# A change to a kernel

A Trainium2 kernel in raw Bass. Each change is traced through the code before it is run; then its result is given, and at the end why.

## The inputs

From the reference program:

~~~python
D_MODEL = 1024
BATCH = 1
SEQ = 256
DEPTH = 2
CONV_DIM = 512
CONV_WIDTH = 3
NSA_HEADS = 8
NSA_GROUPS = 2
HEADS_PER_GROUP = NSA_HEADS // NSA_GROUPS
HEAD_DIM = 64
ROT_DIM = HEAD_DIM // 4
ROPE_THETA = 500000.0
CMP_BLOCK = 32
CMP_STRIDE = 16
CMP_HIDDEN = 256
SLC_BLOCK = 64
N_SELECT = 16
WINDOW = 512
MEM_LEN = 256
MEM_HEADS = 4
MEM_HEAD_DIM = 128
D_FF = 2816
Q_BLOCK = 128
EPS = 1e-6
NEG = -1e30
BIG = 1e30
SPLIT_SIZES = (CONV_DIM, CONV_DIM, CONV_DIM, NSA_HEADS * HEAD_DIM, 6 * NSA_GROUPS * HEAD_DIM, 3 * NSA_HEADS, MEM_HEADS * MEM_HEAD_DIM, 3 * D_MODEL)
MIX_IN = 3 * CONV_DIM + NSA_HEADS * HEAD_DIM + 6 * NSA_GROUPS * HEAD_DIM + 3 * NSA_HEADS + MEM_HEADS * MEM_HEAD_DIM + 3 * D_MODEL
RMS_EPS = 1e-6
SSD_HEAD_DIM = 64
SSD_D_INNER = D_MODEL
SSD_HEADS = SSD_D_INNER // SSD_HEAD_DIM
SSD_GROUPS = 4
SSD_D_STATE = 128
SSD_CONV = 4
SSD_CHUNK = 256
SSD_CONV_DIM = SSD_D_INNER + 2 * SSD_GROUPS * SSD_D_STATE
DIL_HEAD_DIM = 64
DIL_HEADS_PER_GROUP = 8
def setup_inputs(seed=0):
    out = dict(first_inputs(seed))
    for name, value in second_inputs(seed + 1).items():
        if name != "x":
            out[name + "_2"] = value
    return out
def setup_inputs(seed=0):
    import zlib
    import numpy as np
    out = dict(_drawn_inputs(seed))
    spreads = {}
    factors = {'mem_norm': 6.194,
     'cmp_pos_k': 8.0,
     'cmp_k_b1': 31.362,
     'cmp_v_b1': 8.0,
     'even_conv_b_2': 8.0,
     'even_ssd_norm_w_2': 2.826,
     'even_q_norm_2': 8.0,
     'even_k_norm_2': 8.0,
     'odd_norm_w_2': 8.0,
     'odd_q_norm_2': 8.0,
     'odd_k_norm_2': 8.0}
    for name, (base, spread) in spreads.items():
        noise = np.random.default_rng([zlib.crc32(name.encode()), seed]).standard_normal(out[name].shape)
        drawn = base * np.exp(spread * noise) if base else spread * noise
        out[name] = jnp.asarray(drawn.astype(out[name].dtype))
    for name, factor in factors.items():
        out[name] = (out[name] * factor).astype(out[name].dtype)
    return out
~~~

## The kernel

This version passes the check below. Parts that the changes do not touch are left out, as marked.

~~~python
from contextlib import ExitStack
import concourse.bass as bass
import numpy as np
from concourse import mybir
F32 = mybir.dt.float32
F32R = mybir.dt.float32r
I32 = mybir.dt.int32
ALU = mybir.AluOpType
ACT = mybir.ActivationFunctionType
AX = mybir.AxisListType
P = 128
SEQ, NT = 256, 2
D, KD = 1024, 8
# ... lines 14 to 23 left out
SSD_H, DIL_H, MOBA_H = 16, 24, 16
# ... lines 25 to 79 left out
def even_order():
# ... lines 81 to 88 left out
    return order + tiles("eg", range(4)) + block(8)
EVEN_ORDER = even_order()
EVEN_AT = {name: n for n, name in enumerate(EVEN_ORDER)}
# ... lines 92 to 98 left out
Q_TURNS, K_TURNS = ((0,), (1, 2), (3,), (4, 5)), ((6,), (7, 8), (9,), (10, 11))
# ... lines 100 to 117 left out
    kind, at = place(u)
# ... lines 119 to 129 left out
def occupants(units, used, before):
    turn = {u: n for n, u in enumerate(used)}
    last = {place(u): n - len(before) for n, u in enumerate(before) if place(u)[0] == "ring"}
    free_at = []
    for u in units:
        if place(u) not in last:
            held = held_before(u)
            last[place(u)] = turn[units[units.index(u - place(u)[1]) - 1] if held is None else held]
        free_at.append(max(last[place(u)] + 1, 1 - HIGHS))
        last[place(u)] = turn[u]
# ... lines 140 to 142 left out
BANKS = {"G": 2, "T": 2, "Y": 4}
FIRST_BANK = {"G": 0, "T": 2, "Y": 4}
# ... lines 145 to 151 left out
EVEN_UNITS = [("dil", h, 0) for h in range(8)]
ODD_UNITS = [("moba", p, 0) for p in range(MOBA_H // 2)]
Y_STEPS = (7, 8, 10, 12)
LAG = {"mix": 2, "dil": 2, "moba": 1}
SCORE_BUFFERS = 3
BRANCHES = {"nsa": 2, "mem": 1, "dil": 3, "moba": 2}
# ... lines 158 to 162 left out
class Jobs:
    def __init__(self):
        self.turn = dict.fromkeys(BANKS, 0)
        self.count = [0] * 8
        self.number = {}
    def add(self, ring, *name):
        at = FIRST_BANK[ring] + self.turn[ring] % BANKS[ring]
        self.turn[ring] += 1
        self.put(at, *name)
# ... lines 172 to 174 left out
    def norm(self, name):
        for i in range(NT):
            for half in range(2):
                self.add("T", "norm", name, i, half)
# ... lines 179 to 181 left out
    def attention(self, tag, units):
        lag, outputs = LAG[tag], 0
        for s in range(len(units) + lag + 1):
# ... lines 185 to 190 left out
            if 0 <= s - lag < len(units):
                for b in range(BRANCHES[units[s - lag][0]]):
                    self.add("T", "PT", tag, s - lag, b)
# ... lines 194 to 199 left out
    def ffn(self, f):
        self.norm(("ffn", f))
        for i in range(NT if f else 0):
            self.add("T", "gT", i)
# ... lines 204 to 208 left out
def layer_jobs():
# ... lines 210 to 217 left out
    for kind, at in MIX_TILES:
        j.add("G", kind, at)
    for kind, at in ROPED:
        j.add("T", "rot", kind, at)
# ... lines 222 to 227 left out
    for name in (("hidT", 0), ("hidT", 1), ("cmp_kv",), ("cmp_S", 0), ("cmp_S", 1), ("cmp_PT",)):
        j.add("T", *name)
# ... lines 230 to 235 left out
    assert all(j.turn[r] % BANKS[r] == 0 for r in BANKS), j.turn
    return j
def tail_jobs():
# ... lines 239 to 242 left out
    for c in range(11):
        for i in range(NT):
            if c != 8:
                j.add("Y", "eb", c, i)
    for i in range(NT):
        j.add("T", "dt", i)
# ... lines 249 to 259 stand in the diff
    for i in range(NT):
        j.put(2 + i, "eb", 8, i)
    for n in range(8):
        j.add("G", "decay", n)
    j.attention("dil", EVEN_UNITS)
    for n in range(4):
        j.add("T", "yT", n)
# ... lines 267 to 271 left out
    for n in range(8):
        j.add("T", "qkT", "moba", n)
    for s in range(MOBA_H // 2):
        for b in range(2):
            j.add("G", "S", "moba", s, b)
            j.add("T", "PT", "moba", s, b)
# ... lines 278 to 284 left out
CONST = {
    "ident": P, "inv": 1, "causal": 384, "dil0": 384, "dil1": 384, "dil2": 384, "reach": 384,
    "cmp_add": 2 * NCMP, "cmp_one": 2 * NCMP, "upto": P, "ones": P, "rotate": P,
# ... lines 288 to 293 left out
PARAM2 = {
    "ge": KD, "go": KD, "gssd": KD, "cw": 64, "cb": 16, "dtb": SSD_H, "alog": SSD_H, "dskip": SSD_H,
# ... lines 296 to 299 left out
    at, found = 0, {}
# ... lines 301 to 304 left out
def build(nc, weights, par, par2, const, posts, x_in, mem_in, pos_in, out):
    ctx = ExitStack()
    with ctx:
        def sb(name, shape, dt=F32):
            return ctx.enter_context(nc.sbuf_tensor(name, shape, dt))
        def sem(name):
            return ctx.enter_context(nc.semaphore(name))
        def bc(ap, axis, n):
            shape = list(ap.shape)
            shape.insert(axis, n)
            return ap.unsqueeze(axis).broadcast_to(shape)
        psum = ctx.enter_context(nc.psum_tensor("psum", [P, 8, 512], F32))
        full = [sem(f"full{b}") for b in range(8)]
        free = [sem(f"free{b}") for b in range(8)]
        lay = [0]
        class Job:
            def __init__(self, *name, plus=0):
                part = FRONT if name in FRONT.number else LAYER if name in LAYER.number else TAIL
                self.at, n = part.number[name]
                self.bank = psum[:, self.at, :]
                layers_done = DEPTH if part is TAIL else lay[0]
                before = 0 if part is FRONT else layers_done * LAYER.count[self.at] + FRONT.count[self.at]
                self.round = before + n + plus
                self.full, self.free = full[self.at], free[self.at]
            def wait_empty(self, eng):
                eng.wait_ge(self.free, self.round + 1)
            def wait_full(self, eng):
                eng.wait_ge(self.full, self.round + 1)
            def wait_emptied(self, eng):
                eng.wait_ge(self.free, self.round + 2)
# ... lines 335 to 365 left out
        def high_part(eng, u, it=0):
# ... lines 367 to 369 left out
            eng.activation(unit.high, unit.raw, ACT.Copy).then_inc(h_ready, 1)
        def low_part(eng, u, it=0):
            unit = Split(u, it)
            eng.wait_ge(h_ready, unit.count)
            eng.tensor_tensor(unit.low, unit.raw, unit.high.bitcast(F32), ALU.subtract).then_inc(l_ready, 1)
        def parts_made(f, t, it=0):
            return lay[0] * (2 * FT - NT) + it * SLOTS + (f * (FT - NT) + t + 1)
        def input_low(eng, k, i, half):
            eng.wait_ge(nH_ready, 4 * (k - 1) + (2 * i + half + 1))
            ks = slice(4 * half, 4 * half + 4)
            eng.tensor_tensor(hL[:, i, ks, :], h_whole[:, i, ks, :], hH[:, i, ks, :].bitcast(F32), ALU.subtract)\
# ... lines 381 to 395 left out
        REGION = 22656
        region, region_r = two_names("region", [P, REGION])
# ... lines 398 to 404 left out
        def C(name):
            return cst[:, cst_at[name][0]:cst_at[name][1]]
# ... lines 407 to 410 left out
        ident = C("ident")
# ... lines 412 to 426 left out
        class Space:
            def __init__(self, ap, size):
                self.ap, self.size, self.at = ap, size, 0
            def take(self, *shape):
                n = int(np.prod(shape))
                a, self.at = self.at, self.at + n
                assert self.at <= self.size, self.at
                names = "abcd"[:len(shape)]
                return self.ap[:, a:a + n].rearrange(
                    f"p ({' '.join(names)}) -> p {' '.join(names)}", **dict(zip(names, shape)))
        r1 = Space(region[:, :], REGION)
        sg = r1.take(KD * 3, SEQ)
        memT = r1.take(KD, SEQ)
        cos_angle, sin_angle = r1.take(SEQ), r1.take(SEQ)
        at_y = r1.at
        yconvT, ynsaT, ymemT = r1.take(CF, SEQ), r1.take(4, SEQ), r1.take(4, SEQ)
        hmT = region[:, r1.at - 8 * SEQ:r1.at].rearrange("p (k t) -> p k t", k=KD)
        at_q = r1.at
        ropes = r1.take(2, 6, SEQ)
        rope_in, rope_out = ropes[:, 0], ropes[:, 1]
        mergedT = ropes.rearrange("p a b t -> p (a b) t")[:, 0:KD, :]
        hv, vtok = r1.take(2, 2, 4, 32), r1.take(NT, 2 * P)
        at_mk = r1.at
        mkT, mv = r1.take(4, SEQ), r1.take(NT, 512)
        at_g = r1.at
        qmT = r1.take(4, SEQ)
        Pc, PcT = r1.take(NT, NHEAD, 32), r1.take(2, SEQ)
        vc, cstat = r1.take(2, HD), r1.take(4, NT * NHEAD)
        cs, hk = r1.take(NT, NHEAD, NCMP), r1.take(2, 2 * NCMP)
        gate, kcT = r1.take(NT, 24), r1.take(2, NCMP)
# ... lines 457 to 460 left out
        usb, cu, cacc = s1.take(2, SEQ), s1.take(2, SEQ + 2), s1.take(2, SEQ)
        cosT, sinT = s1.take(SEQ), s1.take(SEQ)
        s2 = Space(PTflat, 2304)
        rt = s2.take(2, 2, SEQ)
        flat = s2.take(2, 16, 2, NCMP)
        r2 = Space(region[:, :], REGION)
        first_highs = r2.take(12, SEQ)
        even_mixedT = r2.take(12, SEQ)
        QK = r2.take(2, NT, DIL_H * HD)
        V = r2.take(NT, DIL_H * HD)
# ... lines 471 to 479 stand in the diff
        xp, cv = s3.take(2, SEQ + 3), s3.take(2, SEQ)
        r3 = Space(QK.rearrange("p a b c -> p (a b c)"), 2 * NT * DIL_H * HD)
        odd_mixedT = r3.take(12, SEQ)
        cbm = Sflat[:, 0:4 * 384].rearrange("p (g t) -> p g t", g=4)
        ebuf = PTflat[:, 0:4 * 384].rearrange("p (u h t) -> p u h t", u=2, h=2)
        square, turning = PTflat[:, 0:DIL_H * HD], PTflat[:, DIL_H * HD:DIL_H * HD + 4 * DIL_H * ROT]
# ... lines 486 to 490 left out
        H_ring = region_r[:, 0:HIGHS * UNIT]
# ... lines 492 to 498 left out
        gate_highs = [region_r[:, at_h:at_h + UNIT], region_r[:, at_h + UNIT:at_h + 2 * UNIT],
                      act_r[:, :, :, :].rearrange("p a b t -> p (a b t)"),
                      region_r[:, at_q:at_q + UNIT]]
        cmp_highs = [gpost_r[:, 0, :]]
        flat_parts = region_r[:, at_y + CF * SEQ:at_y + CF * SEQ + 2 * 16 * 4 * NCMP]\
# ... lines 504 to 507 left out
        mergedL = tiles_of(region_r[:, at_q:at_q + KD * SEQ], KD)
        out_highs = [gate_highs[0], gate_highs[1], gate_highs[2]]
        out_highs += [region_r[:, at_y + n * UNIT:at_y + (n + 1) * UNIT] for n in range(3)]
        out_highs += [region_r[:, at_mk + n * UNIT:at_mk + (n + 1) * UNIT] for n in range(2)]
        held_highs = [region_r[:, a:a + UNIT] for a in (at_h, at_h + UNIT, at_mk)]
        held_lows = [region_r[:, a:a + UNIT] for a in (at_mk + UNIT, at_y, at_q)]
        g_late = region_r[:, at_q + 6 * SEQ:at_q + 12 * SEQ].rearrange("p (t h c) -> p t h c", t=3, h=2)
        at_qk, at_yt, at_xtok = 24 * SEQ, 17408, 19456
        evenH = tiles_of(region_r[:, at_qk:at_qk + 12 * SEQ], 12)
        evenL = tiles_of(region_r[:, 12 * SEQ:24 * SEQ], 12)
        even_highs = [region_r[:, at_xtok:at_xtok + UNIT], region_r[:, at_xtok + UNIT:at_xtok + 2 * UNIT],
                      hH_buffer[:, 0:UNIT], hH_buffer[:, UNIT:2 * UNIT], None, None, None,
                      region_r[:, at_yt:at_yt + UNIT], region_r[:, at_yt + UNIT:at_yt + 2 * UNIT]]
        even_highs += [region_r[:, at_qk + n * UNIT:at_qk + (n + 1) * UNIT] for n in (3, 4, 5)]
        oddH = tiles_of(gpost_r[:, :, :].rearrange("p s n -> p (s n)"), KD)
        oddL = tiles_of(region_r[:, at_qk:at_qk + KD * SEQ], KD)
        odd_highs = [region_r[:, at_qk + n * UNIT:at_qk + (n + 1) * UNIT] for n in (3, 4, 5, 2)]
        yH = region_r[:, at_mk:at_mk + 12 * SEQ].rearrange("p (k t) -> p k t", k=12)
        yL = region_r[:, at_y:at_y + 12 * SEQ].rearrange("p (k t) -> p k t", k=12)
# ... lines 527 to 530 left out
        g_parts = region_r[:, at_g:at_g + 4 * SEQ].rearrange("p (h c t) -> p h c t", h=2, c=2)
# ... lines 532 to 559 left out
        cmp_sub, cmp_exp, cmp_p = sem("cmp_sub"), sem("cmp_exp"), sem("cmp_p")
        mx_ready = sem("mx_ready")
        exp_done = sem("exp_done")
        slc_read = sem("slc_read")
        p_ready = sem("p_ready")
        merged = sem("merged")
# ... lines 566 to 571 stand in the diff
        og_ready = sem("og_ready")
        gains_ready, z_ready = sem("gains_ready"), sem("z_ready")
        stored = sem("stored")
        class Own:
            def __init__(self, eng, counted, per_layer):
                self.eng, self.sem, self.per_layer = eng, counted, per_layer
# ... lines 578 to 603 left out
        def unit_base(tag):
            return {"mix": lay[0] * len(MIX_UNITS), "dil": DEPTH * len(MIX_UNITS),
                    "moba": DEPTH * len(MIX_UNITS) + len(EVEN_UNITS)}[tag]
        def prob_tiles(kind, s, b):
# ... lines 608 to 610 left out
            elif kind == "dil":
# ... lines 612 to 615 left out
        def scores_of(kind, s):
            n = s % SCORE_BUFFERS
            if kind == "dil":
# ... lines 619 to 628 left out
        def probs_of(kind, s):
            if kind == "mem":
                return [((0, SEQ), 0), ((SEQ, 2 * SEQ), 1)]
            if kind == "dil":
# ... lines 633 to 682 left out
        def _(pe):
            lay[0] = 0
            used = []
            def mm(bank, lhsT, rhs, start, stop, signal=None):
                ins = pe.matmul(bank, lhsT, rhs, start=start, stop=stop)
                if signal is not None:
                    ins.then_inc(signal, 1)
                elif used:
                    ins.then_inc(used.pop(0), 1)
            def turn(bank, tile, signal=None):
                ins = pe.transpose(bank, tile, ident)
                if signal is not None:
                    ins.then_inc(signal, 1)
                elif used:
                    ins.then_inc(used.pop(0), 1)
# ... lines 698 to 704 left out
            def norm(name, k, tiles=range(NT)):
                for i in tiles:
                    for half in range(2):
# ... lines 708 to 710 left out
                        for kk in range(4):
                            f = 4 * half + kk
                            turn(job.bank[:, kk * P:(kk + 1) * P], xs[:, i, f * P:(f + 1) * P],
# ... lines 714 to 716 left out
            def feature_tile(job, w, rhs, k=KD):
                job.wait_empty(pe)
                for kk in range(k):
                    mm(job.bank[:, 0:SEQ], w[:, kk * P:(kk + 1) * P], rhs[:, kk, :],
# ... lines 721 to 724 left out
            def products(out, lhs, rhs, start, stop, signal=None):
                pairs = ((0, 0), (0, 1), (1, 0))
                for n, (a, b) in enumerate(pairs):
                    mm(out, lhs[a], rhs[b], start and n == 0, stop and n == 2, signal if n == 2 else None)
            def four_rows(job, i, k, first, unit_at, done=lambda kk: None, between=None):
# ... lines 730 to 735 left out
                for kk in fours:
# ... lines 737 to 739 left out
                    mm(job.bank, hH[:, i, kk, :], weights(unit.high, kk), kk == 0, False)
                pe.wait_ge(nL_ready[i], 2 * (k - 1) + first // 4 + 1)
                for kk in fours:
                    mm(job.bank, hL[:, i, kk, :], weights(Split(unit_at(kk // 2)).high, kk), False, False)
                if between is not None:
                    between()
                for kk in fours:
# ... lines 747 to 749 left out
                    mm(job.bank, hH[:, i, kk, :], weights(unit.low, kk), False, kk == KD - 1,
# ... lines 751 to 778 left out
            def ffn(f, k):
# ... lines 780 to 820 left out
                both = [Job("ff", f, i) for i in range(NT)]
# ... lines 822 to 828 left out
                def turned(i):
                    both[i].wait_emptied(pe)
# ... lines 831 to 1011 left out
            def mixer(k):
# ... lines 1013 to 1107 left out
                for i in range(NT):
                    job = Job("cmp_S", i)
                    job.wait_empty(pe)
                    for a in range(4):
                        at = a * 2 * NCMP
                        mm(job.bank[:, at:at + 2 * NCMP], rope_in[:, a, i * P:(i + 1) * P],
# ... lines 1114 to 1116 left out
                def compressed_turned():
# ... lines 1118 to 1120 left out
                    for g in range(2):
                        for i in range(NT):
                            turn(job.bank[:, g * SEQ + i * P:g * SEQ + (i + 1) * P],
# ... lines 1124 to 1209 left out
            def heads_turned(tag, some, tiles):
                for n in some:
                    qk, f = divmod(2 * n, tiles)
                    job = Job("qkT", tag, n)
                    job.wait_empty(pe)
                    base = 4 if tag == "moba" else 0
                    pe.wait_ge(qk_ready, base + 2 * qk + 2)
                    for t in range(2):
                        for i in range(NT):
                            turn(job.bank[:, t * SEQ + i * P:t * SEQ + (i + 1) * P],
                                 QK[:, qk, i, (f + t) * P:(f + t + 1) * P], job.full if t and i else None)
# ... lines 1221 to 1230 left out
            def even_unit(*name):
                return U_EVEN + EVEN_AT[name]
# ... lines 1233 to 1237 left out
            def even_block(c, weave=lambda j: None):
                token_block("eb", c, even_unit("eb", c, 0), last_even, weave)
# ... lines 1240 to 1249 left out
            even_block(1)
            for t in range(5, 10):
                even_tile("xbc", t)
            even_block(2)
# ... lines 1254 to 1257 left out
            for i in range(NT):
                job = Job("dt", i)
                job.wait_empty(pe)
                for kk in range(KD):
                    products(job.bank[:, 0:SSD_H], [h[:, i, kk, :] for h in (hH, hL)],
                             [w[:, kk * SSD_H:(kk + 1) * SSD_H] for w in (unit.high, unit.low)],
                             kk == 0, kk == KD - 1, job.full if kk == KD - 1 else None)
            unit_used(even_unit("dt"), last_even)
            even_block(3)
            pe.wait_ge(conv_act, 16)
            for n in range(4):
# ... lines 1269 to 1271 left out
                for kk in range(4):
                    turn(job.bank[:, kk * P:(kk + 1) * P], xbcT[:, 4 * half + kk, i * P:(i + 1) * P],
                         job.full if kk == 3 else None)
            def state_products(some):
                for g in some:
                    job = Job("cb", g)
                    job.wait_empty(pe)
                    b_, c_ = xbcT[:, 8 + g, :], xbcT[:, 12 + g, :]
                    mm(job.bank[:, 0:SEQ], b_[:, 0:P], c_, True, True)
                    mm(job.bank[:, SEQ:3 * P], b_[:, P:SEQ], c_[:, P:SEQ], True, True, job.full)
            even_block(4)
            state_products((0, 1))
            even_block(5)
            state_products((2, 3))
# ... lines 1286 to 1305 stand in the diff
                pe.wait_ge(l_ready, unit.count)
                for i in range(NT):
                    job = Job("eb", 8, i)
                    if kk == 0:
                        job.wait_empty(pe)
                    products(job.bank, [h[:, i, kk, :] for h in (hH, hL)],
                             [w[:, kk % 2 * 512:(kk % 2 + 1) * 512] for w in (unit.high, unit.low)],
# ... lines 1313 to 1315 left out
            even_tile("eg", 0)
            job.wait_emptied(pe)
            pe.wait_ge(xdt_ready, 1)
            outs = [Job("scan", j) for j in range(4)]
            for n in range(9):
                if n < 8:
                    job = Job("decay", n)
# ... lines 1323 to 1330 stand in the diff
                    last_rows(n - 3)
                if n >= 1:
                    pe.wait_ge(decay_done, n)
                    for hh in range(2):
                        h = 2 * (n - 1) + hh
                        e, cols = ebuf[:, (n - 1) % 2, hh, :], slice(h % 8 * HD, (h % 8 + 1) * HD)
# ... lines 1337 to 1341 left out
                        mm(j0.bank[:, cols], e[:, 0:P], xdt[:, 0, h * HD:(h + 1) * HD], True, True,
                           j0.full if last else None)
                        mm(j1.bank[:, cols], e[:, P:2 * P], xdt[:, 0, h * HD:(h + 1) * HD], True, False)
                        mm(j1.bank[:, cols], e[:, 2 * P:3 * P], xdt[:, 1, h * HD:(h + 1) * HD], False, True,
                           j1.full if last else None)
            all_emptied(pe, [("qkT", "dil", n) for n in range(12)])
            def head_tile(qk, tile, half):
                return QK[half * HD:(half + 1) * HD, qk, :, tile * P:(tile + 1) * P]
            attention("dil", EVEN_UNITS,
# ... lines 1351 to 1355 left out
            def states_turned(i):
                for half in range(2):
                    job = Job("yT", 2 * i + half)
                    job.wait_empty(pe)
                    for kk in range(4):
                        f = 4 * half + kk
                        turn(job.bank[:, kk * P:(kk + 1) * P], ysb[:, i, f * P:(f + 1) * P],
# ... lines 1363 to 1388 left out
            heads_turned("moba", range(4), 8)
            odd_block(5)
            heads_turned("moba", range(4, 8), 8)
# ... lines 1392 to 1416 left out
        def _(act_):
# ... lines 1418 to 1432 left out
            def scale_first(n):
                act_.wait_ge(root_ready, n)
                act_.activation(xs[:, 0, 0:512], x[:, 0, 0:512], ACT.Copy, scale=rstd[:, 0:1]).then_inc(xs_left, 1)
                act_.activation(xs[:, 0, 512:D], x[:, 0, 512:D], ACT.Copy, scale=rstd[:, 0:1]).then_inc(xs_ready, 1)
# ... lines 1437 to 1461 left out
            def norm_parts(name, tiles=range(NT), halves=range(2)):
                for i in tiles:
                    for half in halves:
                        Job("norm", name, i, half).wait_emptied(act_)
                        act_.activation(hH[:, i, 4 * half:4 * half + 4, :],
                                        h_whole[:, i, 4 * half:4 * half + 4, :], ACT.Copy).then_inc(nH_ready, 1)
            def ffn(f, k):
# ... lines 1469 to 1477 left out
                def silu(t, it=0):
                    gate_, job = (Job(name, f, t, plus=2 * it) for name in ("ff", "fu"))
                    gate_.wait_full(act_)
                    act_.activation(halves[:, t % 2, 0, :], gate_.bank[:, 0:SEQ], ACT.Copy).then_inc(half_ready, 1)
# ... lines 1482 to 1484 left out
                    act_.activation(halves[:, t % 2, 1, :], job.bank[:, 0:SEQ], ACT.Copy).then_inc(half_ready, 1)
# ... lines 1486 to 1534 left out
            def copy(job, dst, src, func=ACT.Copy, **kw):
                job.wait_full(act_)
                act_.activation(dst, src, func, **kw).then_inc(job.free, 1)
# ... lines 1538 to 1575 left out
            def mixer(k):
# ... lines 1577 to 1585 left out
                for i in range(NT):
                    job = Job("mv", i)
                    copy(job, mv[:, i, :], job.bank)
                for n, (kind, at) in enumerate(MIX_TILES):
# ... lines 1590 to 1595 left out
                    if kind == "u":
                        copy(job, usb[:, at % 2, :], job.bank[:, 0:SEQ])
                    elif (kind, at) in ROPED:
                        copy(job, rope_in[:, ROPED.index((kind, at)), :], job.bank[:, 0:SEQ])
                    elif kind == "qm":
                        copy(job, qmT[:, at, :], job.bank[:, 0:SEQ])
                for i in range(NT):
# ... lines 1603 to 1606 left out
                    own(act_.activation(vtok[:, i, :], job.bank[:, 0:2 * P], ACT.Copy))
                    copy(job, gate[:, i, :], job.bank[:, 2 * P:2 * P + 24], ACT.Sigmoid)
                high_part(act_, CMP_UNITS[7])
                Job("cg", CF - 1).wait_emptied(act_)
                for c in range(2):
                    job = Job("hid", c)
                    copy(job, usb[0:4 * NCMP, c, :], job.bank[0:4 * NCMP, 0:256])
# ... lines 1614 to 1638 left out
                for g in range(2):
                    rows = slice(g * HD, (g + 1) * HD)
                    own(act_.activation(kcT[rows, g, :], job.bank[rows, 0:NCMP], ACT.Copy))
                copy(job, vc, job.bank[:, HD:3 * HD].rearrange("p (g d) -> p g d", g=2))
                def gate_copy(n):
                    job = Job("gate", *divmod(n, 3))
                    copy(job, sg[:, n, :], job.bank[:, 0:SEQ], ACT.Tanh, scale=0.5)
# ... lines 1646 to 1656 left out
                def gates(s):
# ... lines 1658 to 1661 left out
                    if s == 1:
                        job = Job("cmp_PT")
                        copy(job, PcT, job.bank.rearrange("p (g t) -> p g t", g=2))
# ... lines 1665 to 1668 left out
                def branch_high(g):
# ... lines 1670 to 1677 left out
                    act_.activation(yH[:, a:b, :], y_whole[:, a:b, :], ACT.Copy).then_inc(yH_ready, 1)
# ... lines 1679 to 1685 left out
                def merged_high(g):
                    a, b = MERGED_GROUPS[g]
                    act_.wait_ge(merged, KD * lay[0] + b)
                    act_.activation(mergedH[:, a:b, :], mergedT[:, a:b, :], ACT.Copy).then_inc(mH_ready, 1)
# ... lines 1690 to 1710 left out
            act_.activation(small[:, 14:15], eps, ACT.Copy).then_inc(h_room, HIGHS - 1)
            act_.wait_ge(xs_ready, NT)
            for i in range(NT):
                for half in range(2):
                    act_.wait_ge(hm_ready, NT * i + half + 1)
                    copy(Job("norm", "mem", i, half), memT[:, 4 * half:4 * half + 4, i * P:(i + 1) * P],
# ... lines 1717 to 1737 left out
                some = slice(2 * qk * heads, (2 * qk + 2) * heads)
                act_.activation(stat[:, 2, some], stat[:, 1, some], ACT.Sqrt).then_inc(qk_std, 1)
            def tiles_convolved(some):
                for t in some:
                    highs_to(EVEN_AT["xbc", t] + HIGHS)
                    job = Job("xbc", t)
# ... lines 1744 to 1749 stand in the diff
                        qk_root(1, 0, DIL_H)
                    highs_to(EVEN_AT["eb", c, j] + HIGHS)
                    for n in turned[j]:
                        qk, f = divmod(2 * n, 12)
# ... lines 1754 to 1759 stand in the diff
                        copy(job, QK[:, c // 3, i, c % 3 * 512:(c % 3 + 1) * 512], job.bank)
                    elif c < 9:
                        copy(job, V[:, i, (c - 6) * 512:(c - 5) * 512], job.bank)
                    else:
                        copy(job, Z[:, i, (c - 9) * 512:(c - 8) * 512], job.bank)
            norm_parts("even", [1])
# ... lines 1766 to 1775 left out
            dt3 = dts[:, :, :].rearrange("p k (i h) -> p k i h", i=NT)
            for i in range(NT):
                job = Job("dt", i)
                copy(job, dt3[:, 0, i, :], job.bank[:, 0:SSD_H])
            block_copied(3, root_at=2)
            for n in range(4):
                i, half = n // 2, n % 2
                job = Job("xs", n)
                copy(job, xtok[:, i, half * 512:(half + 1) * 512], job.bank)
            block_copied(4)
            own(act_.activation(neg_a, A2("alog"), ACT.Exp))
            act_.wait_ge(dt_abs, 1)
            act_.activation(dts[:, 2, :], dts[:, 2, :], ACT.Exp, scale=-1.0).then_inc(dt_exp, 1)
            block_copied(5)
            block_copied(6)
            qk_root(1, 1, DIL_H)
# ... lines 1792 to 1801 stand in the diff
                    job = Job("eg", n)
                    copy(job, egT[:, n, :], job.bank[:, 0:SEQ])
                elif n == 6:
                    for u in (U_EO, U_EO + 1):
                        high_part(act_, u)
                act_.wait_ge(decay_in, n + 1)
                e = ebuf[:, n % 2]
                act_.activation(e, e, ACT.Exp).then_inc(decay_exp, 1)
            all_emptied(act_, [("eb", c, i) for c in (9, 10) for i in range(NT)] + [("eg", t) for t in range(4)])
            own(act_.activation(Z[:, :, :], Z[:, :, :], ACT.Silu))
            act_.activation(egT, egT, ACT.Silu).then_inc(z_ready, 1)
            def mixed_high(kk):
                for head in (2 * (kk - 8), 2 * (kk - 8) + 1):
                    Job("PV", "dil", head).wait_emptied(act_)
                act_.activation(evenH[:, kk, :], even_mixedT[:, kk, :], ACT.Copy).then_inc(eH_ready, 1)
            def even_highs_made(s):
                if s == 0:
                    for i in range(NT):
                        job = Job("eb", 8, i)
                        copy(job, V[:, i, 2 * 512:3 * 512], job.bank)
# ... lines 1822 to 1832 left out
            attention("dil", EVEN_UNITS, even_highs_made)
            mixed_high(10)
            for n in range(4):
# ... lines 1836 to 1838 left out
                act_.activation(evenH[:, some, i * P:(i + 1) * P], even_mixedT[:, some, i * P:(i + 1) * P], ACT.Copy)\
# ... lines 1840 to 1851 left out
            for c in range(6):
                split(U_OB, HIGHS if c == 0 else 4 * c + 4, min(4 * c + 8, N_OB + 4))
                for i in range(NT):
                    job = Job("ob", c, i)
                    dst = QK[:, c // 2, i] if c < 4 else V[:, i, :]
                    copy(job, dst[:, c % 2 * 512:(c % 2 + 1) * 512], job.bank)
                if c in (2, 4):
                    qk_root(2, c // 4, MOBA_H)
                if c >= 4:
                    for n in range(4 * (c - 4), 4 * (c - 4) + 4):
                        job = Job("qkT", "moba", n)
                        copy(job, odd_qkT[:, 2 * n:2 * n + 2, :], job.bank.rearrange("p (t s) -> p t s", t=2),
                             scale=A2(("qs_moba", "ks_moba")[n // 4]))
            odd_out_at = {4: (0,), 5: (1, 2), 6: (3, 4), 7: (5, 6), 8: (7,)}
            def mixed_high(p):
                Job("PV", "moba", p).wait_emptied(act_)
                act_.activation(oddH[:, p, :], odd_mixedT[:, p, :], ACT.Copy).then_inc(oH_ready, 1)
# ... lines 1869 to 1883 left out
        def _(dve):
# ... lines 1885 to 1950 left out
            def ffn(f, k, gain):
# ... lines 1952 to 1958 left out
                def gated(t, it=0):
# ... lines 1960 to 1973 left out
                    dve.tensor_tensor(low, g, high.bitcast(F32), ALU.subtract).then_inc(gL_ready, 1)
# ... lines 1975 to 1978 left out
                def first_parts(i):
# ... lines 1980 to 1986 left out
                    dve.tensor_tensor(gL[:, :, cols], job.bank[:, 0:SEQ].rearrange("p (t n) -> p t n", t=2),
                                      gH[:, :, cols].bitcast(F32), ALU.subtract).then_inc(job.free, 1)
# ... lines 1989 to 2091 left out
            def mixer(k, p):
# ... lines 2093 to 2115 left out
                for n, (kind, at) in enumerate(MIX_TILES):
# ... lines 2117 to 2157 left out
                    elif kind == "qm" and at < 2:
# ... lines 2159 to 2164 left out
                        dve.tensor_tensor(flat_parts[:, c, :, 1, :], whole, flat_parts[:, c, :, 0, :].bitcast(F32),
                                          ALU.subtract).then_inc(flat_ready, 1)
# ... lines 2167 to 2190 left out
                dve.tensor_tensor(flat_cs, flat_cs, bc(cstat[:, 0, :], 2, NCMP), ALU.subtract).then_inc(cmp_sub, 1)
# ... lines 2192 to 2359 left out
            def lows_to(n):
                for u in TAIL_SPLIT[lows_done[0]:min(n, N_EVEN)]:
                    low_part(dve, u)
                lows_done[0] = max(lows_done[0], n)
            scaled(1, 7)
            lows_to(HIGHS - 1)
# ... lines 2366 to 2372 left out
            for t in range(16):
                lows_to(EVEN_AT["xbc", t] + 4)
# ... lines 2375 to 2387 left out
            def heads_normed(n, heads, copied, gains, between=None):
# ... lines 2389 to 2392 left out
                sums = stat[:, 0, 0:4 * heads]
                cos2 = C("cos2").rearrange("p (i d) -> p i d", i=NT)
                sin2 = C("sin2").rearrange("p (i d) -> p i d", i=NT)
                t_ = turning[:, 0:4 * heads * ROT].rearrange("p (k h d) -> p k h d", k=4, h=heads)
                for qk in range(2):
                    for i in range(NT):
# ... lines 2399 to 2403 left out
                        own(dve.tensor_reduce(sums[:, at:at + heads], sq.rearrange("p (h d) -> p h d", h=heads),
# ... lines 2405 to 2422 left out
                    for i in range(NT):
# ... lines 2424 to 2434 left out
                        own(dve.tensor_tensor(a, t_[:, 0], t_[:, 1], ALU.subtract))
# ... lines 2436 to 2442 left out
            def time_steps():
                dt3 = dts[:, :, :].rearrange("p k (i h) -> p k i h", i=NT)
# ... lines 2445 to 2448 left out
                own(dve.tensor_scalar(dts[:, 1, :], dts[:, 0, :], 0.0, None, ALU.max))
                own(dve.tensor_scalar(dts[:, 3, :], dts[:, 0, :], -1.0, None, ALU.mult))
                own.settle()
                dve.tensor_tensor(dts[:, 2, :], dts[:, 0, :], dts[:, 3, :], ALU.max).then_inc(dt_abs, 1)
                dve.wait_ge(dt_exp, 1)
                own(dve.tensor_scalar(dts[:, 3, :], dts[:, 2, :], 2.0, None, ALU.add))
                own.settle()
                own(dve.reciprocal(dts[:, 4, :], dts[:, 3, :]))
                own.settle()
                own(dve.tensor_tensor(dts[:, 3, :], dts[:, 2, :], dts[:, 4, :], ALU.mult))
                own.settle()
                own(dve.tensor_tensor(dts[:, 4, :], dts[:, 3, :], dts[:, 3, :], ALU.mult))
                own.settle()
                own(dve.tensor_scalar(dts[:, 5, :], dts[:, 4, :], 1.0 / 17, None, ALU.mult))
                for odd in (15, 13, 11, 9, 7, 5, 3):
                    own.settle()
                    own(dve.scalar_tensor_tensor(dts[:, 5, :], dts[:, 5, :], 1.0 / odd, dts[:, 4, :], ALU.add, ALU.mult))
                own.settle()
                own(dve.scalar_tensor_tensor(dts[:, 5, :], dts[:, 5, :], 1.0, dts[:, 3, :], ALU.add, ALU.mult))
                own.settle()
                own(dve.scalar_tensor_tensor(dts[:, 6, :], dts[:, 5, :], 2.0, dts[:, 1, :], ALU.mult, ALU.add))
                own(dve.tensor_scalar(neg_a, neg_a, -1.0, None, ALU.mult))
                own.settle()
                dve.tensor_tensor(dt3[:, 7], dt3[:, 6], bc(neg_a, 1, NT), ALU.mult).then_inc(a_ready, 1)
            def states_masked(some):
                for g in some:
                    job = Job("cb", g)
                    job.wait_full(dve)
                    dve.tensor_tensor(cbm[:, g, :], job.bank[:, 0:384], C("reach"), ALU.mult).then_inc(job.free, 1)
            def stepped():
                dt3 = dts[:, :, :].rearrange("p k (i h) -> p k i h", i=NT)
                all_emptied(dve, [("xs", n) for n in range(4)])
                own.settle()
                for i in range(NT):
                    ins = dve.tensor_tensor(xdt[:, i, :].rearrange("p (h d) -> p h d", h=SSD_H),
                                            xtok[:, i, :].rearrange("p (h d) -> p h d", h=SSD_H),
# ... lines 2485 to 2487 left out
            def skipped():
                for i in range(NT):
                    own(dve.tensor_tensor(yt[:, i, :].rearrange("p (h d) -> p h d", h=SSD_H),
                                          xtok[:, i, :].rearrange("p (h d) -> p h d", h=SSD_H),
# ... lines 2492 to 2494 left out
            def even_between(*step):
                if step == ("squares", 1, 0):
                    states_masked((2, 3))
                lows_to(EVEN_STEPS[step])
                if step == ("normed", 0, 1):
                    time_steps()
                    states_masked((0, 1))
                    lows_to(42)
                    stepped()
                    lows_to(46)
# ... lines 2505 to 2513 stand in the diff
                for i in range(NT):
                    job = Job("scan", 2 * i + half)
                    job.wait_full(dve)
                    dve.tensor_tensor(ysb[:, i, cols], job.bank, yt[:, i, cols], ALU.add).then_inc(job.free, 1)
            for n in range(9):
                if n >= 1:
# ... lines 2520 to 2524 left out
                if n < 8:
                    job = Job("decay", n)
                    job.wait_full(dve)
                    for hh in range(2):
                        h = 2 * n + hh
                        for i in range(NT):
                            e = ebuf[:, n % 2, hh, 0:SEQ] if i == 0 else ebuf[:, n % 2, hh, SEQ:384]
                            ins = dve.tensor_scalar(e, job.bank[:, hh * SEQ + i * P:(hh + 1) * SEQ],
                                                    acs[:, i * SSD_H + h:i * SSD_H + h + 1], 0.0,
                                                    ALU.subtract, ALU.min)
                            if hh and i:
# ... lines 2536 to 2540 left out
                    lows_to(EVEN_AT["eg", 0] + n + 3)
# ... lines 2542 to 2549 left out
            def mixed_low(kk):
                dve.wait_ge(eH_ready, EO_PARTS[kk] + 1)
                dve.tensor_tensor(evenL[:, kk, :], even_mixedT[:, kk, :], evenH[:, kk, :].bitcast(F32), ALU.subtract)\
# ... lines 2553 to 2581 left out
            attention("dil", EVEN_UNITS, even_out, y_steps)
# ... lines 2583 to 2589 left out
            def states_low(n):
# ... lines 2591 to 2593 left out
                dve.tensor_tensor(evenL[:, some, cols], even_mixedT[:, some, cols], evenH[:, some, cols].bitcast(F32),
                                  ALU.subtract).then_inc(eL_ready, 1)
# ... lines 2596 to 2608 left out
            for head in (6, 7):
                Job("PV", "dil", head).wait_emptied(dve)
# ... lines 2611 to 2666 left out
            def mixed_low(p):
                dve.wait_ge(oH_ready, p + 1)
                dve.tensor_tensor(oddL[:, p, :], odd_mixedT[:, p, :], oddH[:, p, :].bitcast(F32), ALU.subtract)\
# ... lines 2670 to 2674 left out
def constants():
# ... lines 2676 to 2682 left out
    c = {
        "ident": np.eye(P), "causal": added(causal), "dil0": added(causal & (t - s <= 128)),
        "dil1": added(causal & ((t - s) % 4 == 0)), "dil2": added(causal & ((t - s) % 16 == 0)),
    }
    reach = causal.T.astype(float)
# ... lines 2688 to 2715 left out
        at = 0
# ... lines 2717 to 2722 left out
def layer_chunks(v, l):
    def ffn(w_in, w_out, rows_first):
        a, b = ([mtile(w_in, z + t * P) for t in range(FT)] for z in (0, FF))
        o = [w_out[t * P:(t + 1) * P] for t in range(FT)]
        both = [np.concatenate([t[:, k * P:(k + 1) * P] for t in (a[0], a[1], b[0], b[1])], 1) for k in range(KD)]
# ... lines 2728 to 2777 left out
    pieces.update({("eg", t): mtile(w, g0 + t * P) for t in range(4)})
# ... lines 2779 to 2843 left out
~~~

## The check

Each version is built for the chip and then run in the instruction-level simulator with its race detector on. The run must end, and the outputs must be finite and agree with the reference within bounds. A version can fail by a data race, a semaphore race, a deadlock, NaN or inf, wrong values, a read of memory that it has not written, or a refusal by the build. The simulator fills memory that was never written with NaN and refuses most reads of bytes that still belong to an earlier tile. The race detector takes semaphore waits and drains, with what follows from them, as order. Queue order serves between TensorE's matmuls and transposes, except in the row-tile case below; on another engine it does not order a compute instruction's write after an earlier compute instruction's read, whatever the distance. It also counts as data races, when nothing orders them, two engines on one PSUM bank and 32-partition quadrant, reads included; two matmuls from different row tiles of one tiling mode into one bank and quadrant; and two Pool instructions in which different Q7 cores both read or both write the same 16 partitions, the cores being counted from each operand's start partition. A wait on an engine's compute instruction covers its earlier compute instructions. Most reads of SBUF or PSUM bytes last written under another tensor's name are refused, padding included.

## Change 1, to the kernel above

~~~diff
--- before.py
+++ after.py
@@ -249,11 +249,12 @@
     for n in range(4):
         j.add("T", "xs", n)
     for n in range(12):
+        if n == 10:
+            j.add("T", "acs")
         j.add("T", "qkT", "dil", n)
     for g in range(4):
         j.add("G", "cb", g)
-    for name in ("acs", "acsT"):
-        j.add("T", name)
+    j.add("T", "acsT")
     j.four("scan")
     for t in range(4):
         j.put(2 + t % 2, "eg", t)
@@ -471,9 +472,15 @@
         xbcT = r2.take(16, SEQ)
         xtok = r2.take(NT, D)
         dts = r2.take(8, NT * SSD_H)
+        at_acsT = r2.at
         acsT = r2.take(SEQ)
+        acsT_r = region_r[:, at_acsT:at_acsT + SEQ]
         stat = r2.take(4, 2 * NT * DIL_H)
         neg_a = r2.take(SSD_H)
+        at_both = r2.at
+        r2.take(NT * 2 * SSD_H + SSD_H)
+        sums_r = region_r[:, at_both:at_both + NT * 2 * SSD_H].rearrange("p (i c) -> p i c", i=NT)
+        both_r = region_r[:, at_both + NT * 2 * SSD_H:at_both + NT * 2 * SSD_H + SSD_H]
         Z = gpost
         egT = act[:, :, :, :].rearrange("p a b t -> p (a b) t")
         s3 = Space(Sflat, 2304)
@@ -566,6 +573,7 @@
         conv_done, conv_act = sem("conv_done"), sem("conv_act")
         qk_var, qk_std, qk_ready = sem("qk_var"), sem("qk_std"), sem("qk_ready")
         dt_abs, dt_exp, a_ready, xdt_ready = sem("dt_abs"), sem("dt_exp"), sem("a_ready"), sem("xdt_ready")
+        sumH_ready, sumL_ready = sem("sumH_ready"), sem("sumL_ready")
         decay_in, decay_exp, decay_done = sem("decay_in"), sem("decay_exp"), sem("decay_done")
         y_sq, y_std, y_ready = sem("y_sq"), sem("y_std"), sem("y_ready")
         trig_in, trig_done = sem("trig_in"), sem("trig_done")
@@ -1286,20 +1294,24 @@
             even_block(6)
             even_block(7, lambda j: heads_turned("dil", Q_TURNS[j], 12))
             even_block(9)
-            even_block(10, lambda j: heads_turned("dil", K_TURNS[j], 12))
-            pe.wait_ge(a_ready, 1)
-            job = Job("acs")
-            job.wait_empty(pe)
-            a = dts[:, 7, :].rearrange("p (i h) -> p i h", i=NT)
-            mm(job.bank[:, 0:SSD_H], C("upto"), a[:, 0, :], True, True)
-            mm(job.bank[:, SSD_H:2 * SSD_H], C("ones"), a[:, 0, :], True, False)
-            mm(job.bank[:, SSD_H:2 * SSD_H], C("upto"), a[:, 1, :], False, True, job.full)
-            job.wait_emptied(pe)
-            acs = dts[:, 2, :].rearrange("p (i h) -> p i h", i=NT)
+            def summed():
+                pe.wait_ge(a_ready, 1)
+                job = Job("acs")
+                job.wait_empty(pe)
+                a = dts[:, 7, :].rearrange("p (i h) -> p i h", i=NT)
+                mm(job.bank[:, 0:SSD_H], C("upto"), a[:, 0, :], True, True)
+                mm(job.bank[:, SSD_H:2 * SSD_H], C("ones"), a[:, 0, :], True, False)
+                mm(job.bank[:, SSD_H:2 * SSD_H], C("upto"), a[:, 1, :], False, True, job.full)
+            def keys_turned(j):
+                heads_turned("dil", K_TURNS[j], 12)
+                if j == 2:
+                    summed()
+            even_block(10, keys_turned)
+            pe.wait_ge(sumL_ready, 2)
             job = Job("acsT")
             job.wait_empty(pe)
             for i in range(NT):
-                turn(job.bank[0:SSD_H, i * P:(i + 1) * P], acs[:, i, :], job.full if i else None)
+                turn(job.bank[0:2 * SSD_H, i * P:(i + 1) * P], sums_r[:, i, :].bitcast(F32), job.full if i else None)
             def last_rows(kk):
                 u = even_unit("eb", 8, kk // 2)
                 unit = Split(u)
@@ -1323,8 +1335,8 @@
                     job.wait_empty(pe)
                     for hh in range(2):
                         h = 2 * n + hh
-                        mm(job.bank[:, hh * SEQ:(hh + 1) * SEQ], ident[0:SSD_H, h:h + 1].broadcast_to([SSD_H, P]),
-                           acsT[0:SSD_H, :], True, True, job.full if hh else None)
+                        mm(job.bank[:, hh * SEQ:(hh + 1) * SEQ], both_r[0:2 * SSD_H, h:h + 1].broadcast_to([2 * SSD_H, P]),
+                           acsT_r[0:2 * SSD_H, :], True, True, job.full if hh else None)
                 if n < 3:
                     even_tile("eg", n + 1)
                 else:
@@ -1744,6 +1756,12 @@
                     copy(job, xp[:, t % 2, 3:3 + SEQ], job.bank[:, 0:SEQ])
                     if t >= 1:
                         convolved(t - 1)
+            def summed():
+                job = Job("acs")
+                job.wait_full(act_)
+                act_.activation(sums_r[:, :, 0:SSD_H], job.bank[:, 0:2 * SSD_H].rearrange("p (i h) -> p i h", i=NT),
+                                ACT.Copy).then_inc(sumH_ready, 1)
+                copy(job, dts[:, 2, :], job.bank[:, 0:2 * SSD_H])
             def block_copied(c, turned=((), (), (), ()), root_at=None):
                 for j in range(4):
                     if j == root_at:
@@ -1754,6 +1772,11 @@
                         job = Job("qkT", "dil", n)
                         copy(job, QK[:, qk, :, f * P:(f + 2) * P].rearrange("p i (t c) -> p t i c", t=2),
                              job.bank.rearrange("p (t i c) -> p t i c", t=2, i=NT), scale=A2(("qs_dil", "ks_dil")[qk]))
+                    if c == 10 and j == 2:
+                        summed()
+                if c == 10:
+                    job = Job("acsT")
+                    copy(job, acsT_r[0:2 * SSD_H, :], job.bank[0:2 * SSD_H, 0:SEQ])
                 for i in range(NT):
                     job = Job("eb", c, i)
                     if c < 6:
@@ -1792,10 +1815,6 @@
             block_copied(7, Q_TURNS)
             block_copied(9)
             block_copied(10, K_TURNS)
-            job = Job("acs")
-            copy(job, dts[:, 2, :], job.bank[:, 0:2 * SSD_H])
-            job = Job("acsT")
-            copy(job, acsT[0:SSD_H, :], job.bank[0:SSD_H, 0:SEQ])
             for n in range(8):
                 highs_to(EVEN_AT["eg", 0] + n + HIGHS)
                 if n < 4:
@@ -2505,9 +2524,15 @@
             lows_to(33)
             heads_normed(1, DIL_H, even_copied, (A2("qn_dil"), A2("kn_dil")), even_between)
             skipped()
+            dve.tensor_tensor(both_r[0:2 * SSD_H, :], ident[0:2 * SSD_H, 0:SSD_H], ident[0:2 * SSD_H, SSD_H:2 * SSD_H],
+                              ALU.add).then_inc(sumL_ready, 1)
+            lows_to(EVEN_AT["eg", 0])
+            acs = dts[:, 2, :]
+            dve.wait_ge(sumH_ready, 1)
+            Job("acs").wait_emptied(dve)
+            dve.tensor_tensor(sums_r[:, :, SSD_H:2 * SSD_H], acs.rearrange("p (i h) -> p i h", i=NT),
+                              sums_r[:, :, 0:SSD_H].bitcast(F32), ALU.subtract).then_inc(sumL_ready, 1)
             lows_to(EVEN_AT["eg", 0] + 2)
-            Job("acs").wait_emptied(dve)
-            acs = dts[:, 2, :]
             def scanned(half):
                 cols = slice(half * 512, (half + 1) * 512)
                 Job("scan", 2 + half).wait_full(dve)
~~~

### Trace

1. Hunks in order.
- H1: job list; "acs" moves on ring T to before qkT dil 10, "acsT" stays after them.
- H2: new views `acsT_r`, `sums_r`, `both_r` on `region_r`; 80 more floats taken from r2.
- H3: semaphores `sumH_ready`, `sumL_ready`.
- H4: PE; acs matmuls become `summed()`, called in block 10 at j == 2; `job.wait_emptied(pe)` replaced by `wait_ge(sumL_ready, 2)`; transposes read `sums_r` as F32, 32 columns.
- H5: decay matmuls use `both_r` and `acsT_r`, K = 32.
- H6, H7: ACT `summed()` writes `sums_r[:, :, 0:16]` and `dts[:, 2]`; acsT copy moves into `block_copied(10)`.
- H8: old ACT copies removed.
- H9: DVE writes `both_r`, then the low half of `sums_r`.

2. Ring T order. BANKS["T"] = 2, banks 2 and 3. With qkT 0 on bank X and the other called Y: old sequence q8 X, q9 Y, q10 X, q11 Y, acs X, acsT Y. New: q8 X, q9 Y, acs X, q10 Y, q11 X, acsT Y. The job count is unchanged, so later parities hold. PE issues K_TURNS[2] = (9,), then acs, then (10, 11), then acsT. ACT copies q9, `summed()`, q10, q11, acsT. Both match the list. The "cb" jobs sit on ring G and do not interleave. `Job` looks bank and round up by name, so all users follow.

3. Space. r2 before: 3072 + 3072 + 6144 + 3072 + 4096 + 2048 + 256 = 21760 = at_acsT. This agrees with at_xtok = 19456 (21760 − 256 − 2048). Then acsT 256, stat 4·96 = 384, neg_a 16: at_both = 22416. Adding 80 gives 22496 ≤ REGION 22656, 640 bytes spare. The printed views at `at_xtok` end lower: at_xtok + 2·UNIT, with UNIT = 1024 by `kk % 2 * 512`, is 21504. No overlap of these with the new bytes.

4. Names. Does any read meet bytes last written under the other name? `sums_r` is written by ACT (columns 0:16 per i) and DVE (16:32) through `region_r`, and read by DVE and PE through `region_r`, bitcast included. All 128 partitions and 32 columns are written before the transpose. `acsT_r[0:32]` is written by ACT and read by PE as such; the only printed readers of `acsT` were the decay matmuls, now changed. `both_r[0:32]` is written by DVE and read on the same 32 partitions. `dts` stays under `region` for writer and readers. The definition of `two_names` is left out.

5. Bank of acs on ACT. Two activations read it; the first increments `sumH_ready`, the second `job.free`. A wait on the second covers the first, so PE's `wait_empty` for q11 is ordered after both. DVE does not touch this bank in the acs job.

6. Removed `job.wait_emptied(pe)`. It guarded PE's read of `dts[:, 2]`, which PE no longer reads. The new wait is `sumL_ready >= 2`. Both increments come from DVE in queue order, and only the total meets the wait, so no ambiguity arises. The second follows `wait_ge(sumH_ready, 1)` and `Job("acs").wait_emptied(dve)`, so ACT's two writes precede DVE's read and, through it, PE's transposes. `both_r` is covered by the same wait before the decay matmuls.

7. Write of `dts[:, 2]` after earlier reads. DVE reads it in `time_steps`, last in the multiply into `dts[:, 3]`; `a_ready` is incremented by a later DVE instruction. PE waits `a_ready`, signals `job.full`, ACT waits for it. The chain is intact at the earlier position. Old contents of the new bytes belong to the layers; ACT's and DVE's writes follow `a_ready` or the even-layer work, long after, as with neighbouring `neg_a`.

8. Deadlock around acs? PE waits `a_ready` within block 10. `time_steps` runs at ("normed", 0, 1); the qkT 6 to 9 turns already wait `qk_ready >= 4`, which comes after it on DVE. No new dependency.

9. Deadlock around acsT? ACT now waits for acsT full before copying eb 10. PE reaches acsT after finishing block 10 and after `sumL_ready = 2`. Block 10 needs the lows of its four units. DVE runs `lows_to(EVEN_AT["eg", 0])` before waiting on acs. `even_order` ends with eg 0..3 and block 8, so block 10's units come directly before eg 0 and all their lows are issued by that call. The last of them needs its high from ACT: `highs_to(EVEN_AT["eb", c, j] + HIGHS)` at j = 2 precedes `summed()` and, for HIGHS ≥ 2, covers unit (10, 3). Those highs precede nothing that DVE's acs wait blocks. PE's `summed()` at j = 2 therefore never needs a low queued behind the DVE wait. After the subtraction DVE calls `lows_to(eg0 + 2)`, needed only for eg tiles after acsT. ACT at j = 3 calls `highs_to` four or more units ahead, which needs room freed by PE in block 10 only, as in the old order where acsT was also copied after it. Does PE need eb 10 emptied before acsT? acsT uses ring T and waits for q10's copy, which ACT does earlier. The eb 10 banks on ring Y needed eb of an earlier block emptied, done in earlier `block_copied` calls. `token_block` and `highs_to` are left out.

10. The `used` list in `mm`. In `summed()` the first two matmuls carry no signal and would pop a pending entry of `used`, now in mid-block. The `turn` calls of `heads_turned` in the same hook carry no signal for three of four and run first at j = 2, so any pending entry is taken there. An increment on a later PE matmul completes after the earlier ones, per the Trainium skill, "TensorE: Matmul & The Clock Gate": matmuls start and end in program order. The count is unaffected.

11. PSUM flags. acs bank: first matmul start/stop on columns 0:16; second starts on 16:32 and clears the bank's bits, third accumulates on 16:32. The open eb 10 groups lie in ring Y banks 4 to 7, so this start does not clear their bits.

12. Operands. Transpose in [128, 32] F32, out partitions 0:32, 128 columns each, identity [128, 128]: shapes agree, start partition 0. ACT copy [32, 256] from PSUM into `acsT_r`. DVE add reads `ident[0:32, 0:16]` and `ident[0:32, 16:32]`, both starting at partition 0, output at partition 0. Outputs into `region_r` from ACT Copy and DVE `tensor_tensor` are the forms of `high_part` and `low_part`, with the high read back by `.bitcast(F32)`. Decay matmul: lhsT [32, 128] with column step 0, rhs [32, 256], both from `region_r`, hence one dtype, one row tile at partition 0, output 128 partitions. The zero-step stationary operand existed in F32; for the `region_r` dtype the Trainium skill does not say anything against or for it, so this point remains open.

13. Values. `both_r[p, h]` = 1 for p = h and p = 16 + h. Rows 0:16 of `acsT_r` hold high(acs) transposed, rows 16:32 the low. For h = 0: row 0 + row 16; h = 15: row 15 + row 31. The sum is high + low ≈ acs. The high is already rounded, so the copy keeps it; the low loses only second-order bits. Layout: `job.bank[:, 0:32]` as (i h) matches `acs` as (i h). The later DVE use `acs[:, i*16 + h]` keeps its definition.

14. Weighing. No fault follows from the printed lines. The riskiest new access is PE's transpose of `sums_r`, written half by ACT and half by DVE; `pe.wait_ge(sumL_ready, 2)` closes it, through DVE's waits on acs. The residual risks are the zero-step stationary operand in the new dtype and the left-out scheduling helpers. The forecast is a pass.

Verdict before the run: it passes the check (chance of passing: 77 in 100).

### Result

The version passed the check. It also gave the right result on a Trainium2 chip.

## Why change 1 passed

A near version read memory that it had not written, or went out of bounds:

~~~text
RuntimeError: Attempt to read data for sbuf tensor region (id: 21) accessed memory that's potentially conflicting with
  - region_r (line 310, 
~~~

From that version to this one:

~~~diff
--- before.py
+++ after.py
@@ -479,5 +479,5 @@
         neg_a = r2.take(SSD_H)
         at_both = r2.at
-        sums, both = r2.take(NT, 2 * SSD_H), r2.take(SSD_H)
+        r2.take(NT * 2 * SSD_H + SSD_H)
         sums_r = region_r[:, at_both:at_both + NT * 2 * SSD_H].rearrange("p (i c) -> p i c", i=NT)
         both_r = region_r[:, at_both + NT * 2 * SSD_H:at_both + NT * 2 * SSD_H + SSD_H]
@@ -1312,5 +1312,5 @@
             job.wait_empty(pe)
             for i in range(NT):
-                turn(job.bank[0:2 * SSD_H, i * P:(i + 1) * P], sums[:, i, :], job.full if i else None)
+                turn(job.bank[0:2 * SSD_H, i * P:(i + 1) * P], sums_r[:, i, :].bitcast(F32), job.full if i else None)
             def last_rows(kk):
                 u = even_unit("eb", 8, kk // 2)
@@ -2532,5 +2532,5 @@
             Job("acs").wait_emptied(dve)
             dve.tensor_tensor(sums_r[:, :, SSD_H:2 * SSD_H], acs.rearrange("p (i h) -> p i h", i=NT),
-                              sums[:, :, 0:SSD_H], ALU.subtract).then_inc(sumL_ready, 1)
+                              sums_r[:, :, 0:SSD_H].bitcast(F32), ALU.subtract).then_inc(sumL_ready, 1)
             lows_to(EVEN_AT["eg", 0] + 2)
             def scanned(half):
~~~

The weakest place was the 80 new floats at `at_both`, which the code can reach under two tensor names, `region` and `region_r`. The deciding rule comes from the check's description: most reads of bytes last written under another tensor's name are refused. ScalarE writes `sums_r[:, :, 0:SSD_H]` and VectorE writes `sums_r[:, :, SSD_H:2 * SSD_H]`, both through `region_r`.

The passing version reads them back under the same name: `sums_r[:, :, 0:SSD_H].bitcast(F32)` in the VectorE subtraction and `sums_r[:, i, :].bitcast(F32)` in the TensorE transpose. The bare `r2.take(NT * 2 * SSD_H + SSD_H)` only reserves the space.

The near version took `sums` from `r2`, a view of `region`, and read it in both places. Its message names a read of `region` in conflict with `region_r`, but not the instruction. The first refused read is likely the subtraction: the transposes wait for `sumL_ready` to reach 2, and the second increment sits on that subtraction. Whether the near version would go wrong on a chip is not run; both names cover the same bytes.

Order is kept by `pe.wait_ge(sumL_ready, 2)`, which follows VectorE's `dve.wait_ge(sumH_ready, 1)` and `Job("acs").wait_emptied(dve)`.

The trace in hindsight. Step 4 decided it: it matched the writer's and reader's tensor name for `sums_r`, `acsT_r` and `both_r`, where the near version failed. The sums of step 3 recount: 21760, 22416, 22496, 640 bytes spare.

Several steps rested on left-out lines: step 4 on `two_names`; step 3 on UNIT = 1024, inferred from a slice, and on `at_h`, the unprinted offset of printed views such as `gate_highs`, so its "No overlap" is not shown for them; step 7 on which earlier view held the new bytes, since the printed takes of `r1` end below `at_both`; step 8 on where `qk_ready` is incremented; step 9 on `token_block`, `highs_to`, `HIGHS` and block 10's place in `even_order`; step 10 on how `used` is filled.

The pass settles the deadlock doubts of steps 8 and 9. The chip run settles step 12's open point, the zero-step stationary operand from `region_r`, for this shape.

To carry over. When a change adds a buffer in memory that has two tensor names, check that every read uses the name under which the bytes were last written, with `.bitcast` where another dtype is needed.
